# Two-layer trunk with forgetting-attention, state-space and differential-attention branches

A Trainium2 kernel in Tile, and a series of changes to it. Each change is traced through the code, then its result is given.

The kernel runs two layers over 256 tokens; weights stream in chunks through `load_chunk`, which splits each unit into F32R high and low parts, and `bform` or `aform` sums three products per tile in a `pp` bank. The main loop walks the list made by `plan`, and after every evacuation calls `pump`, which advances the generator jobs (`fox_pair`, the `ssd` steps, `rope`, `diff_head`, `transposed`) within a cost budget and in the order of `jobs`. Those calls therefore fix the code order of the attention and state-space jobs. Tile derives every semaphore from the recorded reads and writes and the manual dependencies, and grants the slots of a tag in code order. Score banks come from `pq`, score rows from the five `sc` slots of `sp`, and most other activations from the 41 `a2` slots of `ap`.

## The inputs

The reference program's inputs, by name, type and shape:

~~~text
x: float32 [1, 256, 1024]
norm_w: float32 [2, 1024]
w_in: float32 [2, 1024, 14368]
b_forget: float32 [2, 16]
conv_w: float32 [2, 4, 2048]
conv_b: float32 [2, 2048]
dt_bias: float32 [2, 16]
a_log: float32 [2, 16]
d_skip: float32 [2, 16]
ssm_norm_w: float32 [2, 1024]
diff_lambda: float32 [2, 4, 64]
subln_w: float32 [2, 128]
w_branch: float32 [2, 3, 1024, 1024]
w_out: float32 [2, 1024, 1024]
final_norm_w: float32 [1024]
~~~

## The kernel

This version passes the check below.

~~~python
import math
from contextlib import ExitStack
import numpy as np
import concourse.bass as bass
import concourse.tile as tile
from concourse import mybir
from concourse.masks import make_identity
from concourse._compat import with_exitstack
F32 = mybir.dt.float32
F32R = mybir.dt.float32r
AF = mybir.ActivationFunctionType
ALU = mybir.AluOpType
AX = mybir.AxisListType
P = 128
D = 1024
T = 256
DEPTH = 2
EPS = 1e-6
NEG = -1.0e30
BIG = 3.0e38
KT = D // P
UNITS = 4
KU = KT // UNITS
FQ, FK, FV, FF, FG = 0, 1024, 2048, 3072, 3088
SZ, SX, SB, SC, SDT = 4112, 5136, 6160, 6672, 7184
DQ, DK, DV, DG, MG = 7200, 8224, 9248, 10272, 11296
BUDGET = 3.0
URGENT = 3000
WARM = 24
BEHIND = 1
ACTSQ = (2, 4)
def rope_tables():
    pos = np.arange(T, dtype=np.float32)
    inv = np.float32(500000.0) ** (-np.arange(0, 16, 2, dtype=np.float32) / np.float32(16))
    ang = (pos[:, None] * inv[None, :]).astype(np.float32)
    c, s = np.cos(ang).T, np.sin(ang).T
    cos = np.tile(np.concatenate([c, c]), (8, 1))
    sin = np.tile(np.concatenate([-s, s]), (8, 1))
    return np.ascontiguousarray(np.stack([cos, sin], axis=1).astype(np.float32))
def chunk_list():
    names = []
    names += [("fv0", [("w", FV, 512)]), ("fv1", [("w", FV + 512, 272)]),
              ("fv2", [("w", FV + 784, 240), ("w", FF, 16), ("w", SDT, 16)])]
    col = dict(fq0=FQ, fk0=FK, fg0=FG, fq1=FQ + 512, fk1=FK + 512, fg1=FG + 512,
               sB=SB, sC=SC, sx0=SX, sx1=SX + 512, sz0=SZ, sz1=SZ + 512,
               dq0=DQ, dk0=DK, dv0=DV, dv1=DV + 512, dq1=DQ + 512, dk1=DK + 512, dg0=DG, dg1=DG + 512)
    col.update({f"mg{n}{c}": MG + n * D + 512 * c for n in range(3) for c in range(2)})
    order = ["fq0", "fk0", "fg0", "fq1", "fk1", "fg1", "sB", "sC", "sx0", "sx1", "mg00", "mg01", "wb00", "wb01",
             "sz0", "sz1", "dq0", "dk0", "dv0", "dv1", "dq1", "dk1", "dg0", "dg1",
             "mg10", "mg11", "wb10", "wb11", "mg20", "mg21", "wb20", "wb21", "wo0", "wo1"]
    for k in order:
        if k in col:
            names.append((k, [("w", col[k], 512)]))
        elif k[:2] == "wb":
            names.append((k, [("b" + k[2], 512 * int(k[3]), 512)]))
        else:
            names.append((k, [("o", 512 * int(k[2]), 512)]))
    out, off = [], 0
    for l in range(DEPTH):
        for k, parts in names:
            n = sum(p[2] for p in parts)
            out.append((l, k, parts, off, n))
            off += D * n
    return out, off
def pack_weights(w_in, w_branch, w_out):
    chunks, total = chunk_list()
    flat = np.empty(total, w_in.dtype)
    for l, k, parts, off, n in chunks:
        src = []
        for t, c, m in parts:
            a = w_in[l] if t == "w" else w_out[l] if t == "o" else w_branch[l, int(t[1])]
            src.append(a[:, c:c + m])
        a = np.concatenate(src, axis=1) if len(src) > 1 else src[0]
        flat[off:off + D * n] = a.reshape(UNITS, KU, P, n).transpose(0, 2, 1, 3).reshape(-1)
    return flat
def pack_small(conv_w, conv_b, ssm_norm_w, subln_w):
    rows = np.concatenate([conv_w.reshape(DEPTH, 64, P), conv_b.reshape(DEPTH, 16, P),
                           ssm_norm_w.reshape(DEPTH, 8, P), subln_w.reshape(DEPTH, 1, P)], axis=1)
    return np.ascontiguousarray(rows.transpose(0, 2, 1))
@with_exitstack
def trunk(ctx: ExitStack, tc: tile.TileContext, x, norm_w, weights, small, vectors,
          final_norm_w, rope_t, out):
    nc = tc.nc
    V, S, G, PE = nc.vector, nc.scalar, nc.gpsimd, nc.tensor
    const = ctx.enter_context(tc.tile_pool(name="const", bufs=1))
    wraw = ctx.enter_context(tc.tile_pool(name="wraw", bufs=4))
    wsp = ctx.enter_context(tc.tile_pool(name="wsp", bufs=8))
    ap = ctx.enter_context(tc.tile_pool(name="ap", bufs=41))
    sp = ctx.enter_context(tc.tile_pool(name="sp", bufs=5))
    tp = ctx.enter_context(tc.tile_pool(name="tp", bufs=2))
    sm = ctx.enter_context(tc.tile_pool(name="sm", bufs=2))
    dr = ctx.enter_context(tc.tile_pool(name="dr", bufs=1, space=bass.MemoryType.DRAM))
    pp = ctx.enter_context(tc.tile_pool(name="pp", bufs=3, space=bass.MemoryType.PSUM))
    pq = ctx.enter_context(tc.tile_pool(name="pq", bufs=4, space=bass.MemoryType.PSUM))
    pt = ctx.enter_context(tc.tile_pool(name="pt", bufs=1, space=bass.MemoryType.PSUM))
    SMALL = nc.sync
    def a2(shape=None, dtype=F32):
        return ap.tile(shape or [P, 2, 256], dtype, name="a2")
    def rows():
        return [a2([P, 512]) for _ in range(2)]
    def halves():
        return tuple([a2(dtype=F32R) for _ in range(4)] for _ in range(2))
    def at(half, kt):
        return half[kt // 2][:, kt % 2, :]
    def bank(pool, name):
        return pool.tile([P, 512], F32, name=name)
    ident = const.tile([P, P], F32, name="ident")
    upper = const.tile([P, P], F32, name="upper")
    ones = const.tile([P, P], F32, name="ones")
    bmask = const.tile([P, 384], F32, name="bmask")
    mhalf = const.tile([P, 8], F32, name="mhalf")
    rot = const.tile([P, 2, T], F32, name="rot")
    def constants():
        make_identity(nc, ident)
        G.memset(ones, 1.0)
        G.memset(upper, 1.0)
        G.affine_select(out=upper, in_=upper, pattern=[[1, P]], compare_op=ALU.is_ge,
                        fill=0.0, base=0, channel_multiplier=-1)
        G.memset(bmask, 0.0)
        G.memset(bmask[0:64, 64:P], NEG)
        G.memset(bmask[0:64, 320:384], NEG)
        G.memset(mhalf, -0.5)
    par = [dict() for _ in range(DEPTH)]
    def load_params(l):
        d = par[l]
        lam_init = 0.8 - 0.6 * math.exp(-0.3 * l)
        pT = const.tile([P, 89], F32, name=f"pT{l}")
        nc.sync.dma_start(pT, small[l])
        br = const.tile([P, 320], F32, name=f"br{l}")
        nc.sync.dma_start(br, vectors[l].partition_broadcast(P))
        V.tensor_scalar(out=pT[:, 0:80], in0=pT[:, 0:80], scalar1=0.5, scalar2=None, op0=ALU.mult)
        V.tensor_scalar(out=pT[:, 88:89], in0=pT[:, 88:89], scalar1=0.5 * (1.0 - lam_init),
                        scalar2=None, op0=ALU.mult)
        d["conv"] = lambda j, k: pT[:, k * 16 + j:k * 16 + j + 1]
        d["convb"] = lambda j: pT[:, 64 + j:65 + j]
        d["snw"] = lambda j: pT[:, 80 + j:81 + j]
        d["subln"] = pT[:, 88:89]
        d["bias"] = br[:, 0:32]
        S.activation(out=br[:, 32:48], in_=br[:, 32:48], func=AF.Exp)
        d["ea"] = br[:, 32:48]
        d["dskip"] = br[:, 48:64]
        lv = br[:, 64:320].rearrange("p (a d) -> p a d", d=64)
        ls = const.tile([P, 2], F32, name=f"ls{l}")
        V.tensor_tensor(out=lv[:, 0::2, :], in0=lv[:, 0::2, :], in1=lv[:, 1::2, :], op=ALU.mult)
        V.tensor_reduce(out=ls, in_=lv[:, 0::2, :], axis=AX.X, op=ALU.add)
        S.activation(out=ls, in_=ls, func=AF.Exp)
        nlam = const.tile([P, 1], F32, name=f"nlam{l}")
        V.tensor_tensor(out=nlam, in0=ls[:, 1:2], in1=ls[:, 0:1], op=ALU.subtract)
        V.tensor_scalar(out=nlam, in0=nlam, scalar1=-lam_init, scalar2=None, op0=ALU.add)
        d["nlam"] = nlam
    def rstd_of(ss, n, eps, width):
        r = sm.tile([P, 8], F32, name="rstd")
        V.tensor_scalar(out=r[:, 0:width], in0=ss, scalar1=1.0 / n, scalar2=eps,
                        op0=ALU.mult, op1=ALU.add)
        G.tensor_tensor(out=r[:, 0:width], in0=r[:, 0:width], in1=mhalf[:, 0:width], op=ALU.pow)
        return r
    def split_bank(ps, hi, lo, scale=None):
        if scale is None:
            return (S.copy(out=hi, in_=ps),
                    V.tensor_tensor(out=lo, in0=ps, in1=hi.bitcast(F32), op=ALU.subtract))
        else:
            S.activation(out=hi, in_=ps, func=AF.Copy, scale=scale)
            V.scalar_tensor_tensor(out=lo, in0=ps, scalar=scale, in1=hi.bitcast(F32),
                                   op0=ALU.mult, op1=ALU.subtract)
    def split_rows(src, hi, lo, tt, c):
        ps = bank(pt, "pt")
        for j in range(4):
            PE.transpose(ps[:, j * P:(j + 1) * P], src[:, j * P:(j + 1) * P], ident)
        ts = slice(tt * P, (tt + 1) * P)
        p4 = ps.rearrange("p (i j t) -> p i j t", i=2, t=P)
        for i in range(2):
            last = split_bank(p4[:, i], hi[2 * c + i][:, :, ts], lo[2 * c + i][:, :, ts])
        return last
    def norm_scale(ss):
        V.tensor_reduce(out=ss[:, 0:1], in_=ss, axis=AX.X, op=ALU.add)
        return rstd_of(ss[:, 0:1], D, EPS, 1)
    def norm_apply(xt, xs, r, wb, c):
        V.scalar_tensor_tensor(out=xs[c], in0=xt[c], scalar=r[:, 0:1], in1=wb[c],
                               op0=ALU.mult, op1=ALU.mult)
    chunks, _ = chunk_list()
    def load_chunk(off, total, after=None, behind=()):
        units = []
        for u in range(UNITS):
            raw = wraw.tile([P, KU * 512], F32, name="raw")[:, 0:KU * total]
            o = off + u * KU * P * total
            ins = nc.sync.dma_start(raw, weights[o:o + KU * P * total].rearrange("(p f) -> p f", p=P)).ins
            if u == BEHIND:
                for late in behind:
                    tc.add_manual_dep(late, ins.name, mybir.DependencyInfo(
                        mybir.DependencyClass.NoSync, mybir.DependencyReason.DATA), reason="order")
            hi = wsp.tile([P, KU * 512], F32R, name="whi")[:, 0:KU * total]
            lo = wsp.tile([P, KU * 512], F32R, name="wlo")[:, 0:KU * total]
            with ExitStack() as es:
                if u > 0 and after:
                    for ins in after:
                        es.enter_context(tc.issue_after(ins))
                S.copy(out=hi, in_=raw)
                V.tensor_tensor(out=lo, in0=raw, in1=hi.bitcast(F32), op=ALU.subtract)
            units.append(tuple(t.rearrange("p (k n) -> p k n", k=KU) for t in (hi, lo)))
        return units, total
    ORDER = [(u, k, i) for u in range(UNITS) for k in range(KU) for i in range(3)]
    EARLY = [(u, k, i) for u, i in ((0, 0), (0, 1), (0, 2), (1, 0), (1, 2), (1, 1),
                                    (2, 0), (2, 2), (2, 1), (3, 0), (3, 2), (3, 1)) for k in range(KU)]
    def bform(ch, act, tt, order=ORDER):
        units, n = ch
        ahi, alo = act
        ps = bank(pp, "pp")
        for u, k, i in order:
            whi, wlo = units[u]
            kt = u * KU + k
            ts = slice(tt * P, (tt + 1) * P)
            a, w = ((ahi, whi), (ahi, wlo), (alo, whi))[i]
            PE.matmul(ps[:, 0:n], lhsT=at(a, kt)[:, ts], rhs=w[:, k, 0:n],
                      start=((u, k, i) == order[0]), stop=((u, k, i) == order[-1]))
        return ps
    def aform(ch, act, jj):
        units, n = ch
        ahi, alo = act
        ps = bank(pp, "pp")
        for u in range(UNITS):
            whi, wlo = units[u]
            for k in range(KU):
                kt = u * KU + k
                for j in range(2):
                    c0 = (2 * jj + j) * P
                    for i, (w, a) in enumerate(((whi, ahi), (whi, alo), (wlo, ahi))):
                        PE.matmul(ps[:, j * T:(j + 1) * T], lhsT=w[:, k, c0:c0 + P], rhs=at(a, kt),
                                  start=(kt == 0 and j == 0 and i == 0), stop=(kt == KT - 1 and j == 1 and i == 2))
        return ps
    scr_x = dr.tile([2, P, D], F32, name="scr_x")
    L = [dict() for _ in range(DEPTH)]
    def make_h(l, tt, xt, xs, ss, gap):
        st = L[l]
        if tt == 0:
            st["hT"] = halves()
        with tc.high_priority(URGENT):
            r = norm_scale(ss)
            for c in range(2):
                norm_apply(xt, xs, r, st["nwb"], c)
        yield gap
        with tc.high_priority(URGENT):
            for c in range(2):
                st["split"] = split_rows(xs[c], st["hT"][0], st["hT"][1], tt, c)
        st[f"h{tt}"] = True
    def load_nwb(l):
        L[l]["nwb"] = spread(norm_w[l])
    def spread(vec):
        tiles = rows()
        for c in range(2):
            nc.sync.dma_start(tiles[c], vec[512 * c:512 * c + 512].partition_broadcast(P))
        return tiles
    jobs = []
    slot = [0]
    def start_job(gen, *args):
        jobs.append([gen(*args), slot[0]])
    def pump(budget):
        slot[0] += 1
        i = 0
        while i < len(jobs):
            gen, ready = jobs[i]
            if ready > slot[0]:
                i += 1
                continue
            if budget <= 0 and not (len(jobs[i]) > 2):
                i += 1
                continue
            try:
                r = next(gen)
            except StopIteration:
                jobs.pop(i)
                continue
            if r == "wait":
                pass
            else:
                gap, cost = r if isinstance(r, tuple) else (r, 0.0)
                jobs[i][1] = slot[0] + gap
                budget -= cost
            i += 1
        return budget
    def need(l, *names):
        while any(k not in L[l] for k in names):
            yield "wait"
    def small_chain(l, ps_by_tt):
        st, pr = L[l], par[l]
        v = sm.tile([P, 2, 32], F32, name="sc_v", bufs=1)
        for tt in range(2):
            V.tensor_tensor(out=v[:, tt, :], in0=ps_by_tt[tt], in1=pr["bias"], op=ALU.add)
        V.tensor_scalar(out=v[:, :, 0:16], in0=v[:, :, 0:16], scalar1=-1.0, scalar2=None, op0=ALU.mult)
        m = sm.tile([P, 2, 32], F32, name="sc_m", bufs=1)
        V.scalar_tensor_tensor(out=m, in0=v, scalar=-1.0, in1=v, op0=ALU.mult, op1=ALU.min)
        S.activation(out=m, in_=m, func=AF.Exp)
        s = sm.tile([P, 2, 32], F32, name="sc_s", bufs=1)
        V.tensor_scalar(out=s, in0=m, scalar1=2.0, scalar2=None, op0=ALU.add)
        V.reciprocal(out=s, in_=s)
        V.tensor_tensor(out=s, in0=s, in1=m, op=ALU.mult)
        q = sm.tile([P, 2, 32], F32, name="sc_q", bufs=1)
        V.tensor_tensor(out=q, in0=s, in1=s, op=ALU.mult)
        p = sm.tile([P, 2, 32], F32, name="sc_p", bufs=1)
        V.tensor_scalar(out=p, in0=q, scalar1=2.0 / 15, scalar2=None, op0=ALU.mult)
        for c in (13, 11, 9, 7, 5, 3):
            V.scalar_tensor_tensor(out=p, in0=p, scalar=2.0 / c, in1=q, op0=ALU.add, op1=ALU.mult)
        V.scalar_tensor_tensor(out=p, in0=p, scalar=2.0, in1=s, op0=ALU.add, op1=ALU.mult)
        lm = sm.tile([P, 2, 32], F32, name="sc_l")
        V.scalar_tensor_tensor(out=lm, in0=v, scalar=0.0, in1=p, op0=ALU.max, op1=ALU.add)
        dt = sm.tile([P, 2, 16], F32, name="sc_dt")
        V.tensor_copy(dt, lm[:, :, 16:32])
        for tt in range(2):
            V.scalar_tensor_tensor(out=lm[:, tt, 16:32], in0=lm[:, tt, 16:32], scalar=-1.0,
                                   in1=pr["ea"], op0=ALU.mult, op1=ALU.mult)
        yield 2, 1.5
        ps = bank(pq, "pq")
        for tt in range(2):
            PE.matmul(ps[:, tt * 16:(tt + 1) * 16], lhsT=upper, rhs=lm[:, tt, 16:32],
                      start=True, stop=True)
        acs = sm.tile([P, 2, 16], F32, name="sc_acs")
        V.tensor_copy(acs, ps[:, 0:32].rearrange("p (t h) -> p t h", h=16))
        pf = bank(pq, "pq")
        PE.matmul(pf[0:32, 0:P], lhsT=lm[:, 0, :], rhs=upper, start=True, stop=True)
        PE.matmul(pf[0:32, P:T], lhsT=lm[:, 1, :], rhs=upper, start=True, stop=False)
        PE.matmul(pf[0:16, P:T], lhsT=lm[:, 0, 0:16], rhs=ones, start=False, stop=True)
        cum = sm.tile([32, T], F32, name="sc_cum", bufs=1)
        V.tensor_copy(cum, pf[0:32, 0:T])
        V.tensor_scalar(out=cum[0:16], in0=cum[0:16], scalar1=8.0, scalar2=None, op0=ALU.mult)
        scr = dr.tile([32, T], F32, name=f"scr{l}")
        SMALL.dma_start(scr, cum)
        st.update(dt=dt, acs=acs, scr=scr)
    SPANS = ((0, slice(0, P)), (1, slice(P, 384)))
    def scores(st, pre, b, sc, bias, nm, rs, held):
        j, q, k = b % 2, st[f"{pre}q{b // 2}"], st[f"{pre}k{b // 2}"]
        ps = [bank(pq, "pq") for _ in range(2)]
        for o, qs, n in ((0, slice(0, P), P), (P, slice(P, T), T)):
            for i in range(2):
                r = slice(64 * i, 64 * i + 64)
                mm = PE.matmul(ps[i][:, o:o + n], lhsT=q[r, j, qs], rhs=k[r, j, 0:n], start=True, stop=True)
                if o + i == 0:
                    tc.add_manual_dep(mm.ins, held.name, mybir.DependencyInfo(
                        mybir.DependencyClass.Sync, mybir.DependencyReason.DATA), reason="place for the scores")
        for i in range(2):
            for t, sl in SPANS:
                V.tensor_tensor_reduce(out=sc[:, i, sl], in0=ps[i][:, sl], in1=bias(i)[:, sl], scale=-0.125,
                                       scalar=BIG, op0=ALU.add, op1=ALU.min, accum_out=nm[:, i, t:t + 1])
            for t, sl in SPANS:
                S.activation(out=sc[:, i, sl], in_=sc[:, i, sl], func=AF.Exp, scale=-1.0,
                             bias=nm[:, i, t:t + 1], accum_out=rs[:, i, t:t + 1])
    def fox(l):
        st = L[l]
        yhi, ylo = halves()
        st["_yA"] = [(yhi, ylo), 0]
        for b in range(8):
            start_job(fox_pair, l, b, yhi, ylo)
    def fox_pair(l, b, yhi, ylo):
        st = L[l]
        hb, j = b // 2, b % 2
        yield from need(l, "scr")
        sc = sp.tile([P, 2, 384], F32, name="sc")
        rows = st["scr"][2 * b:2 * b + 2, :]
        SMALL.dma_start(sc[:, :, 0:P], rows[:, 0:P].partition_broadcast(P))
        SMALL.dma_start(sc[:, :, P:384], rows.partition_broadcast(P))
        for i in (0, 2):
            v = sc[:, :, i * P:(i + 1) * P]
            held = G.affine_select(out=v, in_=v, pattern=[[0, 2], [-1, P]], compare_op=ALU.is_ge,
                                   fill=NEG, base=0, channel_multiplier=1).ins
        yield 1, 0.0
        yield from need(l, f"fq{hb}", f"fk{hb}")
        nm = sm.tile([P, 2, 2], F32, name="nm")
        rs = sm.tile([P, 2, 2], F32, name="rs")
        scores(st, "f", b, sc, lambda i: sc[:, i, :], nm, rs, held)
        ri = sm.tile([P, 2, 2], F32, name="ri")
        V.reciprocal(out=ri, in_=rs)
        V.tensor_scalar(out=ri, in0=ri, scalar1=0.5, scalar2=None, op0=ALU.mult)
        for i in range(2):
            for t, sl in SPANS:
                V.tensor_scalar(out=sc[:, i, sl], in0=sc[:, i, sl], scalar1=ri[:, i, t:t + 1],
                                scalar2=None, op0=ALU.mult)
        yield 2, 2.2
        yield from need(l, "fv", f"fg{hb}")
        pTs = []
        for i in range(2):
            ps = bank(pq, "pq")
            for t in range(3):
                PE.transpose(ps[:, t * P:(t + 1) * P], sc[:, i, t * P:(t + 1) * P], ident)
            pT = tp.tile([P, 384], F32, name="pT", bufs=3)
            done = S.copy(out=pT, in_=ps[:, 0:384]).ins
            pTs.append(pT)
        yield 1, 0.0
        po = bank(pt, "pt")
        with tc.high_priority(URGENT):
            for t, o, n in ((0, 0, T), (1, P, P)):
                for i in range(2):
                    h = 2 * b + i
                    mm = PE.matmul(po[64 * i:64 * i + 64, o:T],
                                   lhsT=st["fv"][t][h // 8][:, h % 8 * 64:(h % 8 + 1) * 64],
                                   rhs=pTs[i][:, t * T:t * T + n], start=(t == 0), stop=(t == 1))
                    if t + i == 0:
                        tc.add_manual_dep(mm.ins, done.name, mybir.DependencyInfo(
                            mybir.DependencyClass.Sync, mybir.DependencyReason.DATA), reason="both heads")
        yt = sc[:, 0, 0:T]
        V.tensor_tensor(out=yt, in0=po[:, 0:T], in1=st[f"fg{hb}"][:, j, :], op=ALU.mult)
        S.copy(out=at(yhi, b), in_=yt)
        V.tensor_tensor(out=at(ylo, b), in0=yt, in1=at(yhi, b).bitcast(F32), op=ALU.subtract)
        st["_yA"][1] += 1
        if st["_yA"][1] == 8:
            st["yA"] = st["_yA"][0]
        yield 1, 0.75
    def conv_tile(l, u, xc, j):
        pr = par[l]
        S.activation(out=xc, in_=u, func=AF.Identity, scale=pr["conv"](j, 3), bias=pr["convb"](j))
        for k in (2, 1, 0):
            s = 3 - k
            V.scalar_tensor_tensor(out=xc[:, s:T], in0=u[:, 0:T - s], scalar=pr["conv"](j, k),
                                   in1=xc[:, s:T], op0=ALU.mult, op1=ALU.add)
    def ssd(l):
        st = L[l]
        st["_s"] = dict(n=0)
        start_job(ssd_cb, l)
        for c in range(2):
            for tt in range(2):
                start_job(ssd_x, l, c, tt)
        for g in range(4):
            start_job(ssd_group, l, g)
        for tt in range(2):
            start_job(ssd_norm, l, tt)
    def ssd_cb(l):
        st = L[l]
        yield from need(l, "sB", "sC")
        yield 1
        bT, cT = st["sB"], st["sC"]
        cb = []
        for gp in range(2):
            ps = bank(pq, "pq")
            for i in range(2):
                for b in range(2):
                    o = (2 * i + b) * P
                    PE.matmul(ps[:, o:o + P], lhsT=bT[gp][:, i, b * P:(b + 1) * P],
                              rhs=cT[gp][:, i, b * P:(b + 1) * P], start=True, stop=True)
            m = sm.tile([P, 4, P], F32, name="cb")
            V.tensor_tensor(out=m, in0=ps.rearrange("p (a b) -> p a b", b=P),
                            in1=upper.unsqueeze(1).broadcast_to([P, 4, P]), op=ALU.mult)
            cb.append(m)
        ps = bank(pt, "pt")
        for g in range(4):
            PE.transpose(ps[:, g * P:(g + 1) * P], bT[g // 2][:, g % 2, 0:P], ident)
        btok = sm.tile([P, 512], F32, name="btok", bufs=1)
        S.copy(out=btok, in_=ps)
        e1 = sm.tile([P, 16], F32, name="e1")
        S.activation(out=e1, in_=st["acs"][:, 1, :], func=AF.Exp)
        st.update(cb=cb, btok=btok, e1=e1)
        yield 1, 1.2
    def ssd_x(l, c, tt):
        st, pr = L[l], par[l]
        yield from need(l, f"sx{c}", "dt")
        yield 1
        xc = st[f"sx{c}"]
        if c == 0:
            st[f"xdt{tt}"] = []
            st[f"ys{tt}"] = []
        xdt, y = a2([P, 512]), a2([P, 512])
        st[f"xdt{tt}"].append(xdt)
        st[f"ys{tt}"].append(y)
        ps = bank(pt, "pt")
        for j in range(4):
            PE.transpose(ps[:, j * P:(j + 1) * P], xc[j // 2][:, j % 2, tt * P:(tt + 1) * P], ident)
        p3 = ps.rearrange("p (h d) -> p h d", d=64)
        hs = slice(8 * c, 8 * c + 8)
        o3 = lambda t: t.rearrange("p (h d) -> p h d", d=64)
        V.tensor_tensor(out=o3(xdt), in0=p3,
                        in1=st["dt"][:, tt, hs].unsqueeze(2).broadcast_to([P, 8, 64]), op=ALU.mult)
        V.tensor_tensor(out=o3(y), in0=p3,
                        in1=pr["dskip"][:, hs].unsqueeze(2).broadcast_to([P, 8, 64]), op=ALU.mult)
        st[f"x{c}{tt}"] = True
        yield 1, 1.2
    def ssd_group(l, g):
        st = L[l]
        c = g // 2
        yield from need(l, "acs", "cb", f"x{c}0", f"x{c}1")
        acs = st["acs"]
        dc = [a2() for _ in range(2)]
        for k in range(2):
            r0 = 16 + 4 * g + 2 * k
            SMALL.dma_start(dc[k], st["scr"][r0:r0 + 2, :].partition_broadcast(P))
        yield 1
        if g % 2 == 0:
            st[f"xdd{c}"], st[f"st0{c}"] = rows()
        xdd, st0 = st[f"xdd{c}"], st[f"st0{c}"]
        xdt = [st["xdt0"][c], st["xdt1"][c]]
        y = [st["ys0"][c], st["ys1"][c]]
        ds = sm.tile([P, 4], F32, name="ds")
        for k in range(2):
            V.tensor_tensor(out=ds[:, 2 * k:2 * k + 2], in0=dc[k][:, :, P - 1],
                            in1=acs[:, 0, 4 * g + 2 * k:4 * g + 2 * k + 2], op=ALU.subtract)
        S.activation(out=ds, in_=ds, func=AF.Exp)
        gs = slice(256 * (g % 2), 256 * (g % 2) + 256)
        for i in range(4):
            for b in range(2):
                bs = slice(b * P, (b + 1) * P)
                V.tensor_scalar(out=dc[i // 2][:, i % 2, bs], in0=dc[i // 2][:, i % 2, bs],
                                scalar1=acs[:, b, 4 * g + i:4 * g + i + 1], scalar2=0.0,
                                op0=ALU.subtract, op1=ALU.min)
        for k in range(2):
            S.activation(out=dc[k], in_=dc[k], func=AF.Exp)
        V.tensor_tensor(out=xdd[:, gs].rearrange("p (h d) -> p h d", d=64),
                        in0=xdt[0][:, gs].rearrange("p (h d) -> p h d", d=64),
                        in1=ds.unsqueeze(2).broadcast_to([P, 4, 64]), op=ALU.mult)
        for k in range(2):
            V.tensor_tensor(out=dc[k], in0=dc[k],
                            in1=st["cb"][c][:, 2 * (g % 2):2 * (g % 2) + 2, :].rearrange("p b k -> p (b k)")
                            .unsqueeze(1).broadcast_to([P, 2, 256]), op=ALU.mult)
        yield 2, 3.2
        ps = bank(pt, "pt")
        PE.matmul(ps[:, 0:256], lhsT=st["btok"][:, g * P:(g + 1) * P], rhs=xdd[:, gs], start=True, stop=True)
        S.copy(out=st0[:, gs], in_=ps[:, 0:256])
        ps = bank(pq, "pq")
        for b in range(2):
            for i in range(4):
                h = 4 * (g % 2) + i
                PE.matmul(ps[:, b * 256 + i * 64:b * 256 + (i + 1) * 64],
                          lhsT=dc[i // 2][:, i % 2, b * P:(b + 1) * P], rhs=xdt[b][:, h * 64:(h + 1) * 64],
                          start=True, stop=True)
        for b in range(2):
            V.tensor_tensor(out=y[b][:, gs], in0=y[b][:, gs], in1=ps[:, b * 256:(b + 1) * 256], op=ALU.add)
        yield 1, 0.7
        ps = bank(pq, "pq")
        PE.matmul(ps[:, 0:256], lhsT=st["sC"][c][:, g % 2, P:T], rhs=st0[:, gs], start=True, stop=True)
        tmp = xdd[:, gs]
        V.tensor_tensor(out=tmp.rearrange("p (h d) -> p h d", d=64),
                        in0=ps[:, 0:256].rearrange("p (h d) -> p h d", d=64),
                        in1=st["e1"][:, 4 * g:4 * g + 4].unsqueeze(2).broadcast_to([P, 4, 64]), op=ALU.mult)
        V.tensor_tensor(out=y[1][:, gs], in0=y[1][:, gs], in1=tmp, op=ALU.add)
        st["_s"]["n"] += 1
        if st["_s"]["n"] == 4:
            st["ysd"] = True
        yield 1, 0.7
    def ssd_norm(l, tt):
        st = L[l]
        yield from need(l, "ysd", "sz")
        y = st[f"ys{tt}"]
        for c in range(2):
            V.tensor_tensor(out=y[c], in0=y[c], in1=st["sz"][tt][c], op=ALU.mult)
        ss = sm.tile([P, 4], F32, name="ss4")
        part = lambda t, g: t[g // 2][:, 256 * (g % 2):256 * (g % 2) + 256]
        for g in range(4):
            S.activation(out=part(st["xdt0"], g), in_=part(y, g), func=AF.Square, accum_out=ss[:, g:g + 1])
        r = rstd_of(ss, 256, 4.0 * EPS, 4)
        yield 1, 1.2
        for g in range(4):
            V.tensor_scalar(out=part(y, g), in0=part(y, g), scalar1=r[:, g:g + 1], scalar2=None, op0=ALU.mult)
        yield 1, 0.8
        if tt == 1:
            start_job(transposed, l, "yB", [st["ys0"], st["ys1"]], lambda j: par[l]["snw"](j))
    def transposed(l, name, y, scale):
        yield 1
        yhi, ylo = halves()
        for j2 in range(4):
            ps = bank(pt, "pt")
            for i in range(2):
                j = 2 * j2 + i
                for tt in range(2):
                    PE.transpose(ps[:, i * T + tt * P:i * T + (tt + 1) * P], y[tt][j // 4][:, j % 4 * P:(j % 4 + 1) * P], ident)
            for i in range(2):
                j = 2 * j2 + i
                split_bank(ps[:, i * T:(i + 1) * T], at(yhi, j), at(ylo, j), scale(j))
            if j2 == 3:
                L[l][name] = (yhi, ylo)
            if j2 % 2:
                yield (1, 1.6)
    swap = [i ^ 8 for i in range(32)]
    def rope(l, c):
        st = L[l]
        q, k = st[f"_dq{c}"], st[f"_dk{c}"]
        rp = tp.tile([P, 2, T], F32, name="rp", bufs=1)
        views = []
        for hp_ in range(2):
            for t, src in enumerate((q, k)):
                for m in range(2):
                    b0 = 64 * hp_ + 32 * t + 16 * m
                    views.append((rp[b0:b0 + 16], src[hp_][64 * m:64 * m + 16]))
        for d_, s_ in views:
            SMALL.dma_start(d_, s_)
        yield 1
        sw = tp.tile([P, 2, T], F32, name="sw")
        V.stream_shuffle(out=sw, in_=rp, mask=swap)
        V.tensor_tensor(out=sw, in0=sw, in1=rot[:, 1, :].unsqueeze(1).broadcast_to([P, 2, T]), op=ALU.mult)
        V.tensor_tensor(out=rp, in0=rp, in1=rot[:, 0, :].unsqueeze(1).broadcast_to([P, 2, T]), op=ALU.mult)
        V.tensor_tensor(out=rp, in0=rp, in1=sw, op=ALU.add)
        for d_, s_ in views:
            SMALL.dma_start(s_, d_)
        yield 2, 2.4
        for key, src in (("dq", q), ("dk", k)):
            for jj in range(2):
                st[f"{key}{2 * c + jj}"] = src[jj]
        yield 1, 0.0
    def diff(l):
        L[l]["_d"] = 0
        for h in range(8):
            start_job(diff_head, l, h)
    def diff_head(l, h):
        st, pr = L[l], par[l]
        yield from need(l, f"dq{h // 2}", f"dk{h // 2}")
        sc = sp.tile([P, 2, 384], F32, name="sc")
        held = G.memset(sc[:, 0, 0:1], 0.0).ins
        nm = sm.tile([P, 2, 2], F32, name="dnm")
        rs = sm.tile([P, 2, 2], F32, name="drs")
        scores(st, "d", h, sc, lambda i: bmask, nm, rs, held)
        ri = sm.tile([P, 2, 2], F32, name="dri")
        V.reciprocal(out=ri, in_=rs)
        V.tensor_scalar(out=ri[:, 1, :], in0=ri[:, 1, :], scalar1=pr["nlam"], scalar2=None, op0=ALU.mult)
        for t, sl in SPANS:
            V.tensor_scalar(out=sc[:, 1, sl], in0=sc[:, 1, sl], scalar1=ri[:, 1, t:t + 1], scalar2=None,
                            op0=ALU.mult)
            V.scalar_tensor_tensor(out=sc[:, 0, sl], in0=sc[:, 0, sl], scalar=ri[:, 0, t:t + 1],
                                   in1=sc[:, 1, sl], op0=ALU.mult, op1=ALU.add)
        yield 2, 2.3
        yield from need(l, "dv", "dg")
        hc, hs = h // 4, slice(h % 4 * P, (h % 4 + 1) * P)
        if f"yd{hc}" not in st:
            st[f"yd{hc}"] = rows()
        ps = bank(pq, "pq")
        for t in range(3):
            PE.transpose(ps[:, t * P:(t + 1) * P], sc[:, 0, t * P:(t + 1) * P], ident)
        pT = tp.tile([P, 384], F32, name="pT", bufs=3)
        S.copy(out=pT, in_=ps[:, 0:384])
        yield 1, 0.0
        v0, v1 = (v[hc] for v in st["dv"])
        po = bank(pt, "pt")
        PE.matmul(po[:, 0:P], lhsT=pT[:, 0:P], rhs=v0[:, hs], start=True, stop=True)
        PE.matmul(po[:, P:T], lhsT=pT[:, P:T], rhs=v0[:, hs], start=True, stop=False)
        PE.matmul(po[:, P:T], lhsT=pT[:, T:384], rhs=v1[:, hs], start=False, stop=True)
        ss = sm.tile([P, 2], F32, name="ss2")
        junk = sc[:, 1, 0:P]
        for tt in range(2):
            S.activation(out=junk, in_=po[:, tt * P:(tt + 1) * P], func=AF.Square, accum_out=ss[:, tt:tt + 1])
        r = rstd_of(ss, P, EPS, 2)
        for tt in range(2):
            V.scalar_tensor_tensor(out=st[f"yd{hc}"][tt][:, hs], in0=po[:, tt * P:(tt + 1) * P],
                                   scalar=r[:, tt:tt + 1], in1=st["dg"][tt][hc][:, hs],
                                   op0=ALU.mult, op1=ALU.mult)
        st["_d"] += 1
        yield 1, 0.5
        if st["_d"] == 8 and "_dt" not in st:
            st["_dt"] = True
            start_job(transposed, l, "yC", [[st[f"yd{c}"][tt] for c in range(2)] for tt in range(2)],
                      lambda j: pr["subln"])
    def plan(l):
        st = L[l]
        items = []
        def slot_of(key, tt, c):
            tiles = st.setdefault("_" + key, [{}, {}])[tt]
            if c not in tiles:
                tiles[c] = a2([P, 512])
            return tiles[c]
        def v_evac(key, c0, n, last, extra=None):
            def f(tt, ps):
                S.copy(out=slot_of(key, tt, c0 // 512)[:, c0 % 512:c0 % 512 + n], in_=ps[:, 0:n])
                if extra:
                    extra(tt, ps)
                if last and tt == 1:
                    st[key] = st["_" + key]
            return f
        def fv_small(tt, ps):
            st.setdefault("_sm", {})[tt] = ps
            if tt == 1:
                start_job(small_chain, l, [st["_sm"][t][:, 240:272] for t in range(2)])
        def gate_evac(key, c0, last):
            def f(tt, ps):
                t = slot_of(key, tt, c0 // 512)
                S.activation(out=t, in_=ps, func=AF.Tanh, scale=0.5)
                V.scalar_tensor_tensor(out=t, in0=t, scalar=1.0, in1=ps, op0=ALU.add, op1=ALU.mult)
                if last and tt == 1:
                    st[key] = st["_" + key]
            return f
        def mg_evac(nb, c):
            def f(tt, ps):
                if tt == 0:
                    st[f"mg{nb}{c}"] = rows()
                S.activation(out=st[f"mg{nb}{c}"][tt], in_=ps, func=AF.Tanh, scale=0.5)
            return f
        def t_evac(key):
            def f(jj, ps):
                t = a2()
                S.copy(out=t, in_=ps.rearrange("p (a t) -> p a t", t=T))
                st[f"{key[0:2]}{2 * int(key[2]) + jj}"] = t
            return f
        def r_evac(key):
            def f(jj, ps):
                t = a2()
                st.setdefault("_" + key, []).append(t)
                S.copy(out=t, in_=ps.rearrange("p (a t) -> p a t", t=T))
                if jj == 1 and key[:2] == "dk":
                    start_job(rope, l, int(key[2]))
            return f
        def g_evac(key):
            def f(jj, ps):
                t = a2()
                p3 = ps.rearrange("p (a t) -> p a t", t=T)
                S.activation(out=t, in_=p3, func=AF.Tanh, scale=0.5)
                V.scalar_tensor_tensor(out=t, in0=t, scalar=1.0, in1=p3, op0=ALU.add, op1=ALU.mult)
                st[f"{key[0:2]}{2 * int(key[2]) + jj}"] = t
            return f
        def c_evac(key, j0):
            def f(jj, ps):
                t = a2()
                u = tp.tile([P, 2, T], F32, name="sw")
                S.copy(out=u, in_=ps.rearrange("p (a t) -> p a t", t=T))
                for i in range(2):
                    conv_tile(l, u[:, i, :], t[:, i, :], j0 + 2 * jj + i)
                S.activation(out=u, in_=t, func=AF.Tanh)
                V.scalar_tensor_tensor(out=t, in0=u, scalar=1.0, in1=t, op0=ALU.add, op1=ALU.mult)
                st.setdefault("_" + key, []).append(t)
                if jj == 1:
                    st[key] = st["_" + key]
            return f
        def merge(tt):
            if tt == 0:
                st["mT"] = halves()
            yield 1
            with tc.high_priority(URGENT):
                for c in range(2):
                    split_rows(st[f"m{c}"][tt], st["mT"][0], st["mT"][1], tt, c)
            st[f"mT{tt}"] = True
        def wb_evac(nb, c):
            def f(tt, ps):
                t = st[f"mg{nb}{c}"][tt]
                if nb == 0 and tt == 0:
                    st[f"m{c}"] = st[f"mg{nb}{c}"]
                m = st[f"m{c}"][tt]
                V.scalar_tensor_tensor(out=t, in0=t, scalar=1.0, in1=ps, op0=ALU.add, op1=ALU.mult)
                if nb > 0:
                    V.tensor_tensor(out=m, in0=m, in1=t, op=ALU.add)
                if nb == 2 and c == 1:
                    start_job(merge, tt)
            return f
        def wo_evac(c):
            def f(tt, ps):
                xr = st["xres"][tt]
                if c == 0:
                    st[f"xs{tt}"] = (rows(), sm.tile([P, 4], F32, name="ss"))
                xs, ss = st[f"xs{tt}"]
                last = l + 1 == DEPTH
                with tc.high_priority(URGENT):
                    for q in range(2):
                        qs = slice(256 * q, 256 * q + 256)
                        V.scalar_tensor_tensor(out=xr[c][:, qs], in0=ps[:, qs], scalar=0.5,
                                               in1=xr[c][:, qs], op0=ALU.mult, op1=ALU.add)
                        S.activation(out=xs[c][:, qs], in_=xr[c][:, qs], func=AF.Square,
                                     accum_out=ss[:, 2 * c + q:2 * c + q + 1])
                if c == 1 and not last:
                    for cc in range(2):
                        SMALL.dma_start(scr_x[tt][:, 512 * cc:512 * cc + 512], xr[cc])
                    start_job(make_h, l + 1, tt, xr, xs, ss, 1)
                if c == 1 and last:
                    with tc.high_priority(URGENT):
                        xw = a2([P, 512])
                        V.tensor_tensor(out=xw, in0=xr[1], in1=st["fw"][1], op=ALU.mult)
                        r = norm_scale(ss)
                        S.activation(out=xs[1], in_=xw, func=AF.Copy, scale=r[:, 0:1])
                        norm_apply(xr, xs, r, st["fw"], 0)
                        for cc in range(2):
                            oc = slice(512 * cc, 512 * cc + 512)
                            nc.sync.dma_start(out[0, tt * P:(tt + 1) * P, oc], xs[cc])
            return f
        def start(gen):
            return lambda: gen(l)
        def h():
            return st["hT"]
        def A(key, ev, pre=None, act=h, wait=None):
            items.append(dict(kind="A", n=1, act=act, evac=[ev], pre=pre, wait=wait, l=l, key=key))
        def B(key, evs, act=h, pre=None, wait=None, flag="h"):
            items.append(dict(kind="B", n=len(evs), act=act, evac=evs, pre=pre, wait=wait, l=l, key=key, flag=flag))
        B("fv0", [v_evac("fv", 0, 512, False), v_evac("fv", 512, 272, False)])
        B("fv2", [v_evac("fv", 784, 240, True, fv_small)])
        A("fq0", t_evac("fq0"), pre=start(fox))
        A("fk0", t_evac("fk0"))
        A("fg0", g_evac("fg0"))
        A("fq1", t_evac("fq1"))
        A("fk1", t_evac("fk1"))
        A("fg1", g_evac("fg1"))
        A("sB", c_evac("sB", 8), pre=start(ssd))
        A("sC", c_evac("sC", 12))
        A("sx0", c_evac("sx0", 0))
        A("sx1", c_evac("sx1", 4))
        def mgroup(nb):
            for c in range(2):
                B(f"mg{nb}{c}", [mg_evac(nb, c)])
        def wgroup(nb, key):
            for c in range(2):
                B(f"wb{nb}{c}", [wb_evac(nb, c)], act=lambda: st[key], wait=key)
        mgroup(0)
        wgroup(0, "yA")
        for c in range(2):
            B(f"sz{c}", [gate_evac("sz", 512 * c, c == 1)])
        A("dq0", r_evac("dq0"), pre=start(diff))
        A("dk0", r_evac("dk0"))
        for c in range(2):
            B(f"dv{c}", [v_evac("dv", 512 * c, 512, c == 1)])
        A("dq1", r_evac("dq1"))
        A("dk1", r_evac("dk1"))
        for c in range(2):
            B(f"dg{c}", [gate_evac("dg", 512 * c, c == 1)])
        mgroup(1)
        wgroup(1, "yB")
        mgroup(2)
        def load_res():
            st["xres"] = [rows() for _ in range(2)]
            for tt in range(2):
                src = x[0, tt * P:(tt + 1) * P, :] if l == 0 else scr_x[tt]
                for c in range(2):
                    nc.sync.dma_start(st["xres"][tt][c], src[:, 512 * c:512 * c + 512])
            if l + 1 < DEPTH:
                load_nwb(l + 1)
            else:
                st["fw"] = spread(final_norm_w)
        B("wb20", [wb_evac(2, 0), wb_evac(2, 1)], act=lambda: st["yC"], pre=load_res, wait="yC")
        B("wo0", [wo_evac(0), wo_evac(1)], act=lambda: st["mT"], flag="mT")
        return items
    items = plan(0) + plan(1)
    queue = list(chunks)
    loaded = []
    def prefetch(n, after=None, behind=()):
        while queue and n > 0:
            l_, k_, _, off, m = queue.pop(0)
            loaded.append((l_, k_, load_chunk(off, m, after, behind)))
            n -= 1
    constants()
    xt = [rows() for _ in range(2)]
    def load_x(tt):
        for c in range(2):
            cs = slice(512 * c, 512 * c + 512)
            yield nc.sync.dma_start(xt[tt][c], x[0, tt * P:(tt + 1) * P, cs]).ins
    warm = bank(pq, "pq")
    for i in range(WARM):
        PE.transpose(warm[:, (i % 4) * P:(i % 4 + 1) * P], ident, ident)
    list(load_x(0))
    load_nwb(0)
    x1 = list(load_x(1))
    for tt in range(2):
        xs, ss = rows(), sm.tile([P, 4], F32, name="ss")
        with tc.high_priority(URGENT):
            for q in range(4):
                qs = slice(256 * (q % 2), 256 * (q % 2) + 256)
                a, b = xs[q // 2][:, qs], xt[tt][q // 2][:, qs]
                if q < ACTSQ[tt]:
                    S.activation(out=a, in_=b, func=AF.Square, accum_out=ss[:, q:q + 1])
                else:
                    V.tensor_tensor_reduce(out=a, in0=b, in1=b, scale=1.0,
                                           scalar=0.0, op0=ALU.mult, op1=ALU.add, accum_out=ss[:, q:q + 1])
        g = make_h(0, tt, xt[tt], xs, ss, 1)
        next(g)
        if tt == 0:
            for _ in g:
                pass
            prefetch(1, [i.ins for i in L[0]["split"]], x1)
            prefetch(1)
        else:
            jobs.append([g, 1])
    for idx, it in enumerate(items):
        if it["key"] == "dq0" and it["l"] == 0:
            with tc.issue_after(L[0]["split"][0].ins), tc.issue_after(L[0]["split"][1].ins):
                load_params(1)
            nc.sync.dma_start(rot, rope_t)
        if it["pre"]:
            it["pre"]()
        l = it["l"]
        if it["wait"]:
            n = 0
            while it["wait"] not in L[l]:
                assert jobs
                pump(100.0)
                n += 1
            if n > 1:
                print("forced", l, it["key"], n)
        prefetch(it["n"])
        got = [loaded.pop(0) for _ in range(it["n"])]
        assert got[0][:2] == (l, it["key"]), (got[0][:2], it["key"])
        if idx == 0:
            ch, act = got[0][2], it["act"]()
            it["evac"][0](0, bform(ch, act, 0, EARLY))
            while "h1" not in L[0]:
                pump(BUDGET)
            it["evac"][0](1, bform(ch, act, 1))
            pump(BUDGET)
            got, it["evac"] = got[1:], it["evac"][1:]
            with tc.issue_after(L[0]["split"][0].ins), tc.issue_after(L[0]["split"][1].ins):
                load_params(0)
        for s in range(2):
            for (_, _, ch), ev in zip(got, it["evac"]):
                if it["kind"] == "A":
                    ev(s, aform(ch, it["act"](), s))
                else:
                    while f"{it['flag']}{s}" not in L[l]:
                        pump(100.0)
                    ev(s, bform(ch, it["act"](), s))
                pump(BUDGET)
    while jobs:
        pump(100.0)
def kernel(x, norm_w, w_in, b_forget, conv_w, conv_b, dt_bias, a_log, d_skip, ssm_norm_w, diff_lambda,
           subln_w, w_branch, w_out, final_norm_w):
    import concourse.bacc as bacc
    from concourse.bass_utils import run_bass_kernel_spmd
    g = np.ascontiguousarray
    vectors = np.concatenate([b_forget, dt_bias, a_log, d_skip, np.reshape(diff_lambda, (DEPTH, 256))], axis=1)
    named = [("x", x), ("norm_w", norm_w),
             ("weights", pack_weights(np.asarray(w_in), np.asarray(w_branch), np.asarray(w_out))),
             ("small", pack_small(*(np.asarray(a) for a in (conv_w, conv_b, ssm_norm_w, subln_w)))),
             ("vectors", vectors), ("final_norm_w", final_norm_w), ("rope", rope_tables())]
    nc = bacc.Bacc("TRN2", target_bir_lowering=False, num_devices=1)
    arrays, args = {}, []
    for name, a in named:
        a = g(a)
        arrays[f"in_{name}_dram"] = a
        args.append(nc.dram_tensor(f"in_{name}_dram", a.shape, mybir.dt.from_np(a.dtype),
                                   kind="ExternalInput").ap())
    args.append(nc.dram_tensor("out_0_dram", (1, T, D), F32, kind="ExternalOutput").ap())
    with tile.TileContext(nc, schedule_with_timeline_sim=True) as tc:
        trunk(tc, *args)
    r = run_bass_kernel_spmd(nc, [arrays], core_ids=[0])
    return r.results[0]["out_0_dram"]
~~~

## The check

Each version is built for the chip and then run in the instruction-level simulator with its race detector on. The run must end, and the outputs must be finite and agree with the reference within bounds. A version can fail by a data race (a PSUM bank conflict among them), a semaphore race, a deadlock, NaN or inf, wrong values, a read of memory that it has not written, or a refusal by the build. The simulator fills memory that was never written with NaN and refuses most reads of bytes that still belong to an earlier tile. Tile gives a tile its slot at its first write; tiles of one tag take their slots in the order in which the code first writes them, while other ready work may be reordered; a deadlock over slots is found when the kernel is built.

## Change 1, to the kernel above

~~~diff
--- before.py
+++ after.py
@@ -91,8 +91,8 @@
     sm = ctx.enter_context(tc.tile_pool(name="sm", bufs=2))
     dr = ctx.enter_context(tc.tile_pool(name="dr", bufs=1, space=bass.MemoryType.DRAM))
     pp = ctx.enter_context(tc.tile_pool(name="pp", bufs=3, space=bass.MemoryType.PSUM))
-    pq = ctx.enter_context(tc.tile_pool(name="pq", bufs=4, space=bass.MemoryType.PSUM))
-    pt = ctx.enter_context(tc.tile_pool(name="pt", bufs=1, space=bass.MemoryType.PSUM))
+    pq = ctx.enter_context(tc.tile_pool(name="pq", bufs=3, space=bass.MemoryType.PSUM))
+    pt = ctx.enter_context(tc.tile_pool(name="pt", bufs=2, space=bass.MemoryType.PSUM))
     SMALL = nc.sync
     def a2(shape=None, dtype=F32):
         return ap.tile(shape or [P, 2, 256], dtype, name="a2")
~~~

The change moves one PSUM bank from pool `pq` to pool `pt`, giving three `pq` slots and two `pt` slots. Two things are to be checked: whether `pp`, `pq` and `pt` together still fit the eight PSUM banks, and whether with three `pq` slots the two banks that `scores` takes at once are always freed by work that needs no later `pq` tile.

`bank` makes `[P, 512]` F32 tiles of 2048 bytes per partition. The Trainium skill's PSUM page gives eight banks of 2 KiB per partition, and 3 + 3 + 2 = 8, so the pools fit.

The `scores` banks are freed by `tensor_tensor_reduce`, which needs an `sc` slot; `sp` has five. Fox pairs 5 to 7 reuse the slots of pairs 0 to 2, whose transposes are traced during chunk `fg0`, before chunk `fk1` lets pairs 4 to 7 score.

Heads 0 to 3 of `diff_head` keep four slots until `dg1`'s second half publishes `dg`. The second `rope` computes after `dg0`'s first half and, two pumps on, publishes after `dg1`'s first half. Heads precede `rope` in `jobs`, so the next `pump` traces the transposes of heads 0 to 3, then the scores of heads 4 and 5. Head 4 takes the fifth slot. Later heads reuse slots released by a step that takes a `pt` bank and no `pq` tile, so no bank waits on a later `pq` tile.

Verdict: it passes the check.

Result: the version passed the check.

## Change 2, on top of change 1

~~~diff
--- before.py
+++ after.py
@@ -325,16 +325,14 @@
         SMALL.dma_start(scr, cum)
         st.update(dt=dt, acs=acs, scr=scr)
     SPANS = ((0, slice(0, P)), (1, slice(P, 384)))
-    def scores(st, pre, b, sc, bias, nm, rs, held):
+    def scores(st, pre, b, sc, bias, nm, rs):
         j, q, k = b % 2, st[f"{pre}q{b // 2}"], st[f"{pre}k{b // 2}"]
         ps = [bank(pq, "pq") for _ in range(2)]
-        for o, qs, n in ((0, slice(0, P), P), (P, slice(P, T), T)):
-            for i in range(2):
-                r = slice(64 * i, 64 * i + 64)
-                mm = PE.matmul(ps[i][:, o:o + n], lhsT=q[r, j, qs], rhs=k[r, j, 0:n], start=True, stop=True)
-                if o + i == 0:
-                    tc.add_manual_dep(mm.ins, held.name, mybir.DependencyInfo(
-                        mybir.DependencyClass.Sync, mybir.DependencyReason.DATA), reason="place for the scores")
+        with tc.high_priority(URGENT):
+            for o, qs, n in ((0, slice(0, P), P), (P, slice(P, T), T)):
+                for i in range(2):
+                    r = slice(64 * i, 64 * i + 64)
+                    PE.matmul(ps[i][:, o:o + n], lhsT=q[r, j, qs], rhs=k[r, j, 0:n], start=True, stop=True)
         for i in range(2):
             for t, sl in SPANS:
                 V.tensor_tensor_reduce(out=sc[:, i, sl], in0=ps[i][:, sl], in1=bias(i)[:, sl], scale=-0.125,
@@ -358,13 +356,13 @@
         SMALL.dma_start(sc[:, :, P:384], rows.partition_broadcast(P))
         for i in (0, 2):
             v = sc[:, :, i * P:(i + 1) * P]
-            held = G.affine_select(out=v, in_=v, pattern=[[0, 2], [-1, P]], compare_op=ALU.is_ge,
-                                   fill=NEG, base=0, channel_multiplier=1).ins
+            G.affine_select(out=v, in_=v, pattern=[[0, 2], [-1, P]], compare_op=ALU.is_ge,
+                            fill=NEG, base=0, channel_multiplier=1)
         yield 1, 0.0
         yield from need(l, f"fq{hb}", f"fk{hb}")
         nm = sm.tile([P, 2, 2], F32, name="nm")
         rs = sm.tile([P, 2, 2], F32, name="rs")
-        scores(st, "f", b, sc, lambda i: sc[:, i, :], nm, rs, held)
+        scores(st, "f", b, sc, lambda i: sc[:, i, :], nm, rs)
         ri = sm.tile([P, 2, 2], F32, name="ri")
         V.reciprocal(out=ri, in_=rs)
         V.tensor_scalar(out=ri, in0=ri, scalar1=0.5, scalar2=None, op0=ALU.mult)
@@ -588,7 +586,7 @@
         for key, src in (("dq", q), ("dk", k)):
             for jj in range(2):
                 st[f"{key}{2 * c + jj}"] = src[jj]
-        yield 1, 0.0
+        yield 1, 2.4
     def diff(l):
         L[l]["_d"] = 0
         for h in range(8):
@@ -597,10 +595,9 @@
         st, pr = L[l], par[l]
         yield from need(l, f"dq{h // 2}", f"dk{h // 2}")
         sc = sp.tile([P, 2, 384], F32, name="sc")
-        held = G.memset(sc[:, 0, 0:1], 0.0).ins
         nm = sm.tile([P, 2, 2], F32, name="dnm")
         rs = sm.tile([P, 2, 2], F32, name="drs")
-        scores(st, "d", h, sc, lambda i: bmask, nm, rs, held)
+        scores(st, "d", h, sc, lambda i: bmask, nm, rs)
         ri = sm.tile([P, 2, 2], F32, name="dri")
         V.reciprocal(out=ri, in_=rs)
         V.tensor_scalar(out=ri[:, 1, :], in0=ri[:, 1, :], scalar1=pr["nlam"], scalar2=None, op0=ALU.mult)
~~~

The change drops `held`, its dependency and the `memset` in `diff_head`, raises the priority of the score matmuls, and charges `rope`'s last step 2.4. Two things are to be checked: whether `scores` holding two of three `pq` banks can always obtain its `sc` slot without a later `pq` tile, and whether every part of `sc` that `diff_head` reads is written first without the `memset`.

`rope` publishes in the step that ends in `yield 1, 2.4`, and every `diff_head` job stands before it in `jobs` while none stands behind it. The charge therefore defers no step, and the earlier `yield 2, 2.4` still puts the second publication after `dg1`'s first half.

`dg1`'s second half publishes `dg`, so the next `pump` traces the transposes of heads 0 to 3 and then the scores of heads 4 and 5. Slots of tag `pq` follow that order whatever the priority. Head 4 takes the fifth `sc` slot. Head 5 may hold two of three banks, but its slot comes from head 0's last step, which uses a `pt` bank. Fox pairs 5 to 7 likewise follow the transposes of pairs 0 to 2.

In `diff_head` the reduce takes `in1` from `bmask` and `in0` from the bank. `SPANS` covers columns 0 to 127 and 128 to 383 for both `i`, so all 2 × 384 columns of `sc` are written before `Exp`, the scaling or a transpose reads them. The `memset` covered one column of these.

Verdict: it passes the check.

Result: the version passed the check.

## Change 3, on top of change 2

~~~diff
--- before.py
+++ after.py
@@ -328,11 +328,10 @@
     def scores(st, pre, b, sc, bias, nm, rs):
         j, q, k = b % 2, st[f"{pre}q{b // 2}"], st[f"{pre}k{b // 2}"]
         ps = [bank(pq, "pq") for _ in range(2)]
-        with tc.high_priority(URGENT):
-            for o, qs, n in ((0, slice(0, P), P), (P, slice(P, T), T)):
-                for i in range(2):
-                    r = slice(64 * i, 64 * i + 64)
-                    PE.matmul(ps[i][:, o:o + n], lhsT=q[r, j, qs], rhs=k[r, j, 0:n], start=True, stop=True)
+        for o, qs, n in ((0, slice(0, P), P), (P, slice(P, T), T)):
+            for i in range(2):
+                r = slice(64 * i, 64 * i + 64)
+                PE.matmul(ps[i][:, o:o + n], lhsT=q[r, j, qs], rhs=k[r, j, 0:n], start=True, stop=True)
         for i in range(2):
             for t, sl in SPANS:
                 V.tensor_tensor_reduce(out=sc[:, i, sl], in0=ps[i][:, sl], in1=bias(i)[:, sl], scale=-0.125,
@@ -582,7 +581,6 @@
         V.tensor_tensor(out=rp, in0=rp, in1=sw, op=ALU.add)
         for d_, s_ in views:
             SMALL.dma_start(s_, d_)
-        yield 2, 2.4
         for key, src in (("dq", q), ("dk", k)):
             for jj in range(2):
                 st[f"{key}{2 * c + jj}"] = src[jj]
~~~

The change drops the priority block around the score matmuls and removes the yield in `rope` between its write-back DMAs and the publishing of `dq` and `dk`. Two things are to be checked: whether the earlier `diff_head` steps leave a code order in which `pq` and `sp` slots are granted without a cycle, and whether the score matmuls still wait for the DMAs that write `q` and `k`.

`diff_head` fills `sc` in its first step and then stops at `yield from need(l, "dv", "dg")`; `dg` appears with `dg1`'s second half. The second `rope` computes in the `pump` after `dg0`'s first half and now publishes in that same step. Heads 4 and 5 score after `dg0`'s second half, heads 6 and 7 after `dg1`'s first half. All sixteen score banks thus precede any head's transposes in code order.

Heads 0 to 4 hold the five `sp` slots. Head 5's matmuls fill two of the three `pq` banks, and its `tensor_tensor_reduce` waits for an `sc` slot. Head 6 takes the third bank and waits for its second. An `sc` slot returns only after its head's transposes, whose `pq` tile comes behind those of heads 6 and 7. A bank for head 6 returns only through head 5's reduce. The circle is closed.

The score matmuls read tiles that the traced write-back DMAs write, so Tile still orders them; that place holds. The build stops at the slots.

Verdict: it deadlocks.

Result: the version deadlocked.

~~~text
DeadlockException: Deadlock detected!
Tile sc_4002 (needed by I-4011, InstCustomDveAnt from kernel.py::337) is waiting for a slot of tag 'sc' (without tag= or offset=, a tile's tag is its name) of pool 'sp' (bufs=5); all of that tag's slots are held by sc_3450, sc_3474, sc_3549, sc_3573, sc_3978.
Tile pq_4082 (needed by I-4084, InstMatmult from kernel.py::334) is waiting for a slot of tag 'pq' (without tag= or offset=, a tile's tag is its name) of pool 'pq' (bufs=3); all of that tag's slots are held by pq_4005, pq_4006, pq_4081.
Tile pp_4482 (needed by I-4483, InstMatmult from kernel.py::213) is waiting for a slot of tag 'pp' (without tag= or offset=, a tile's tag is its name) of pool 'pp' (bufs=3); all of that tag's slots are held by pp_4318, pp_4380, pp_4432.
[cut]
~~~

## Change 4, to the kernel above

~~~diff
--- before.py
+++ after.py
@@ -85,7 +85,7 @@
     const = ctx.enter_context(tc.tile_pool(name="const", bufs=1))
     wraw = ctx.enter_context(tc.tile_pool(name="wraw", bufs=4))
     wsp = ctx.enter_context(tc.tile_pool(name="wsp", bufs=8))
-    ap = ctx.enter_context(tc.tile_pool(name="ap", bufs=41))
+    ap = ctx.enter_context(tc.tile_pool(name="ap", bufs=36))
     sp = ctx.enter_context(tc.tile_pool(name="sp", bufs=5))
     tp = ctx.enter_context(tc.tile_pool(name="tp", bufs=2))
     sm = ctx.enter_context(tc.tile_pool(name="sm", bufs=2))
~~~

The change lowers the `ap` pool, which holds every `a2` tile, from 41 slots to 36. Two things are to be checked: whether from `fox` through `ssd_group` each `a2` tile's slot comes from a tile whose last reader needs no later `a2` tile, and whether from `load_res` through `wo_evac` and `make_h` the tiles `xres`, `mT`, `yC` and the next `hT` meet the same condition.

Through `fox` at most 22 `a2` tiles are live. The peak comes after `mg00`, once groups 2 and 3 load `dc`: `hT` 8, `yA` 8, `sC` 2, `xdt` and `ys` 8, `xdd` and `st0` 2, `mg00` 2, and `dc` of groups 1 to 3, 6. That is 36, so the first `mg01` tile is the thirty-seventh and must wait.

The next `pump` traces group 1's matmuls, the last readers of its two `dc` tiles and of one `xdt` tile. They need one `pt` and one `pq` bank, and their results go to `st0` and `y`, which already have slots. Three slots return, enough for that tile, the second `xdd` and the other `mg01` tile. No later `a2` tile is needed. From `wb00` to `mg21` at most 34 are live.

`load_res` runs after `mg21`, the last reader of `hT`. There `yC` 8, `mg2` 4, merged rows 4, `xres` 4, norm rows 2 and `mT` 8 make 30. In `wo_evac`, `yC` and `mg2` are finished, and `xs` 4 with the next `hT` 8 again make at most 30, below 36.

Verdict: it passes the check.

Result: the version passed the check.
